# A change to a kernel

A Trainium2 kernel in raw Bass. Each change is traced through the code before it is run; then its result is given, and at the end why.

## The inputs

From the reference program:

~~~python
D_MODEL = 1024
BATCH = 1
SEQ = 128
DEPTH = 2
DEC_BATCH = 1
DEC_SEQ = 512
PAST_LEN = 128
GRID_W = 64
ROPE_BASE = 10000.0
NORM_EPS = 1e-6
NEG_INF = -1e30
QBLOCK = 128
N_BRANCH = 4
BRANCH_W = 256
RET_H = 4
RET_DK = 64
RET_DV = 64
RET_CHUNK = 128
WIN_HQ = 4
WIN_HKV = 2
WIN_HD = 64
WINDOW = 128
WIN_BLOCK = 128
DIFF_H = 4
DIFF_D = 32
DIFF_DV = 2 * DIFF_D
MLA_H = 4
MLA_NOPE = 64
MLA_ROPE = 32
MLA_V = 64
MLA_QRANK = 256
MLA_KVRANK = 128
D_FF = 2816
CONV_W = 3
IN_SPLITS = (RET_H * RET_DK, RET_H * RET_DK, RET_H * RET_DV, RET_H * RET_DV, WIN_HQ * WIN_HD, WIN_HKV * WIN_HD, WIN_HKV * WIN_HD, DIFF_H * 2 * DIFF_D, DIFF_H * 2 * DIFF_D, DIFF_H * DIFF_DV, MLA_QRANK, MLA_KVRANK, MLA_ROPE)
IN_WIDTH = sum(IN_SPLITS)
kernel_name = 'hybrid_diffusion_step'
~~~

The reference program's inputs, by name, type and shape:

~~~text
x_prompt: float32 [1, 128, 1024]
x_sample: float32 [1, 512, 1024]
state_ret: float32 [1, 2, 2, 4, 64, 64]
cache_win_k: float32 [1, 2, 128, 2, 64]
cache_win_v: float32 [1, 2, 128, 2, 64]
cache_diff_k: float32 [1, 2, 128, 4, 64]
cache_diff_v: float32 [1, 2, 128, 4, 64]
cache_mla_ckv: float32 [1, 2, 128, 128]
cache_mla_krope: float32 [1, 2, 128, 32]
c: float32 [1, 1024]
c_ctx: float32 [1024]
w_mod: float32 [2, 1024, 6144]
b_mod: float32 [2, 6144]
g_mix: float32 [2, 1024]
w_in: float32 [2, 1024, 2720]
ret_decay: float32 [2, 2, 4]
win_sink: float32 [2, 4]
diff_lambda: float32 [2, 4, 32]
g_diff: float32 [2, 64]
g_mla_q: float32 [2, 256]
w_mla_uq: float32 [2, 256, 384]
g_mla_kv: float32 [2, 128]
w_mla_ukv: float32 [2, 128, 512]
w_branch: float32 [2, 4, 256, 1024]
w_gate: float32 [2, 1024, 4096]
b_gate: float32 [2, 4096]
w_out: float32 [2, 1024, 1024]
g_ffn: float32 [2, 1024]
w_up: float32 [2, 1024, 5632]
b_up: float32 [2, 5632]
w_conv: float32 [2, 3, 5632]
b_conv: float32 [2, 5632]
w_down: float32 [2, 2816, 1024]
g_final: float32 [1024]
~~~

## The kernel

This version passes the check below. Parts that the changes do not touch are left out, as marked.

~~~python
import math
from contextlib import ExitStack
import numpy as np
import concourse.bass as bass
from concourse import mybir
F32 = mybir.dt.float32
F32R = mybir.dt.float32r
ACT = mybir.ActivationFunctionType
ALU = mybir.AluOpType
AX = mybir.AxisListType
P = 128
D = 1024
KD = D // P
DEPTH = 2
CTX = 128
LAT = 512
TOK = CTX + LAT
T = TOK // P
NL = LAT // P
HALF = TOK // 2
# ... lines 21 to 26 left out
FFT = D_FF // P
BW = 256
# ... lines 29 to 31 left out
BANK = 512
# ... lines 33 to 55 left out
    at, where = 0, {}
# ... lines 57 to 112 left out
for a, (br, t, h) in enumerate(HEADS):
# ... lines 114 to 118 left out
    n, at = br - 1, 8 + 5 * (br - 1)
# ... lines 120 to 141 left out
for br in (1, 2, 3):
    FILLS += ([("gate", 16)] if br == 2 else []) + [item for step in FILL[br] for item in step]
FILL_BANK = {("gate", c): 7 for c in list(range(EARLY)) + [16]}
for br in (1, 2, 3):
# ... lines 146 to 148 left out
    return next(i for i, step in enumerate(FILL[br]) if ("gate", 16 * (br - 1) + 4 * mp + 3) in step)
ROUND_AT = {1: (8, 21)}
for br in (2, 3):
# ... lines 152 to 164 left out
def build(nc, a, outs):
# ... lines 166 to 168 left out
    with ctx:
        slab = nc.alloc_sbuf_tensor("slab", [P, (nc.sbuf_usable_end - 1344) // 4], F32)
        top = [1536]
        def at(name, shape, dtype=F32, offset=None):
            size = int(np.prod(shape[1:])) * 4
            if offset is None:
                offset = top[0]
                top[0] += (size + 31) // 32 * 32
            assert offset + size <= nc.sbuf_usable_end - 64, (name, offset + size)
            return nc.alloc_sbuf_tensor_at(name, shape, dtype, offset=offset)
# ... lines 179 to 184 left out
        ones = at("ones", [P, P])
# ... lines 186 to 192 left out
        state0 = at("state0", [P, 2, 2, 64])
# ... lines 194 to 205 left out
        st5 = at("st5", [P, 4, 20])
        stat = at("stat", [P, 7, 8])
        eps_c = at("eps_c", [P, 1])
        token = at("token", [P, 1])
        BASE = (top[0] + 31) // 32 * 32
        Z0, Z1, TMP, PR, PTR, OR, FM, OTR = (BASE + b for b in (0, 10240, 20480, 26624, 36864, 41984, 47104, 69632))
# ... lines 212 to 214 left out
        sq_q = at("sq_q", [P, T, BW], offset=FM + 15488)
        z_mq = at("z_mq", [P, T, 384], offset=Z1)
        v_mla = at("v_mla", [P, T + 1, BW], offset=Z0 + T * 160 * 4)
# ... lines 218 to 224 stand in the diff
        probs_x = at("probs_x", [P, 2, TOK], offset=FM + 15488)
        probs_t = at("probs_t", [P, 2, T, P], offset=PTR)
# ... lines 227 to 233 stand in the diff
        qdec = at("qdec", [P, 4, P], offset=FM + 12288)
        kd = at("kd", [P, 2, 8, 64], offset=FM + 14336)
        states = at("states", [P, 2, NL, 2, 64], offset=FM + 18432)
        st_dec = at("st_dec", [P, 2, 4, P], offset=PR)
        q_dec = at("q_dec", [P, 2, 4, P], offset=PR + 4096)
        state_c = at("state_c", [P, 4, 64], offset=PR + 8192)
        wq_t, wk_t = at("wq_t", [P, 2, TOK], offset=FM), at("wk_t", [P, 2, KEYS], offset=FM + 5120)
        dq_t, dk_t = at("dq_t", [P, 2, TOK], offset=FM), at("dk_t", [P, 2, KEYS], offset=FM + 5120)
        mq_t, mk_t = at("mq_t", [P, 4, TOK], offset=FM), at("mk_t", [P, 4, KEYS], offset=FM + 10240)
        cq_t, ckv_t = at("cq_t", [P, 2, TOK], offset=PR), at("ckv_t", [P, KEYS], offset=PR + 5120)
        o_t = [at("o_t0", [P, 2, TOK], offset=OTR), at("o_t1", [P, 2, TOK], offset=OR)]
# ... lines 245 to 274 left out
        ident = c("ident")
        ps = ctx.enter_context(nc.psum_tensor("ps", [P, 8 * BANK], F32))
        def state_of(r, n):
            return state0[:, r] if n == (0, NL - 1)[r] else states[:, r, n]
        def bank(b, lo=0, hi=BANK):
            return ps[:, b * BANK + lo:b * BANK + hi]
# ... lines 281 to 284 left out
        def tok2(b):
            return ps[:, b * BANK:(b + 2) * BANK].rearrange("p (a n) -> p a n", a=2)[:, :, 0:HALF]
        def two(ap):
            return ap.rearrange("p (a n) -> p a n", a=2)
        BMOD, GMIX, GFFN, BGATE, BUP, BCONV, GDIFF, WCONV = 0, 48, 56, 64, 96, 140, 184, (185, 229, 273)
        class Signal:
            def __init__(self, name, per_layer=1):
                self.sem, self.per = ctx.enter_context(nc.semaphore(name)), per_layer
# ... lines 293 to 308 left out
        z_mm, z_done = Signal("in_product", 6 * T), Signal("z_ready", 6 * T)
# ... lines 310 to 315 left out
        kdec_done, dmask_done = Signal("key_decay_ready"), Signal("decay_mask_ready")
        rt_mm, rt_done = Signal("ret_transposed", T), Signal("ret_qk_ready", T)
        kd_done, u_mm = Signal("keys_decayed", T), Signal("state_products", T)
# ... lines 319 to 327 stand in the diff
        norm_done = Signal("probs_normed", N_HEADS)
        pt_mm, pt_done = Signal("probs_transposed", N_HEADS), Signal("probs_t_ready", N_HEADS)
        pv_mm, oev_done = Signal("pv_product", N_HEADS // 2), Signal("heads_out", 3 * T)
# ... lines 331 to 343 left out
        vstep, vstart = Signal("vector_step"), Signal("vector_start")
        def counts(li):
            def now(sig, k):
                assert k > 0
                return li * sig.per + k
# ... lines 349 to 397 left out
        TAIL = 6 * BANK + 256
# ... lines 399 to 413 left out
        def unit_source(kind, i, li):
# ... lines 415 to 430 left out
            if kind == "up":
                src = a["w_up"][one].rearrange("l (k p) (s f) -> p (l k) s f", p=P, s=2)
# ... lines 433 to 462 left out
        def _(sp):
# ... lines 464 to 468 left out
            for li in range(DEPTH):
# ... lines 470 to 502 left out
                for u, (kind, i, _) in enumerate(UNITS):
                    src, k, n = unit_source(kind, i, li)
# ... lines 505 to 534 left out
        def _(pe):
            mm, tr = nc.tensor.matmul, nc.tensor.transpose
            pe.wait_ge(start_loaded.sem, 80)
            tr(bank(7, 0, 16), crow[:, :], ident[0:16, 0:16]).then_inc(cond_t.sem, 1)
# ... lines 539 to 548 left out
            for li in range(DEPTH):
# ... lines 550 to 584 left out
                def token_sums(i):
                    pe.wait_ge(ss_done[i].sem, now(ss_done[i], 1))
                    for t in range(T):
                        last = mm(bank(4, t, t + 1), ss[:, t * P:(t + 1) * P], ones[:, 0:1], start=True, stop=True)
                    last.then_inc(ss_mm.sem, 1)
                def spread_rstd(i):
                    pe.wait_ge(diag_done.sem, now(diag_done, i + 1))
# ... lines 592 to 598 stand in the diff
                        steps = [(k4, t) for k4 in range(4) for t in range(T)] if half == 0 else \
                            [(k4, t) for t in range(T) for k4 in range(4)]
                        for k4, t in steps:
                            k = 4 * half + k4
                            if g == 0 and t == 0:
                                pe.wait_ge(h_done.sem, now(h_done, k + 1))
                            b = (base + t) % 8
                            if k == 0 and g in (1, 4) and b < 2:
                                pe.wait_ge(z_done.sem, now(z_done, T * (g - 1) + b + 1))
                            if k == 0 and g == 5:
                                pe.wait_ge(z_done.sem, now(z_done, 3 * T + b + 1 if b < 5 else 4 * T + b - 4))
                            for q, (xi, wi) in enumerate(((0, 0), (0, 1), (1, 0))):
                                last = mm(bank(b, 0, n), (h_hi, h_lo)[xi][:, k, t * P:(t + 1) * P], w_hl[wi][:, k4, :],
# ... lines 612 to 624 stand in the diff
                    cols = slice(half * HALF, half * HALF + HALF)
                    for k in range(KD):
                        last = product3([bank(FILL_BANK[("gate", q)], 0, HALF)], w_hl, lambda w: w[:, k, m % 2 * P:(m % 2 + 1) * P], (h_hi[:, k, cols], h_lo[:, k, cols]),
# ... lines 628 to 641 left out
                def attention(br):
                    head0 = 4 * T * (br - 1)
                    for i in range(STEPS):
# ... lines 645 to 688 left out
                        if LAG <= i < 4 * T + LAG:
# ... lines 690 to 698 left out
                            for j in range(nb):
                                at_ = ps[:, TAIL:TAIL + P] if j == 4 else bank(pt_bank(br, a_), j * P, j * P + P)
# ... lines 701 to 719 left out
                pe.wait_ge(z_done.sem, now(z_done, T + 3))
                fill(("gate", 0))
                for t in range(T):
                    pe.wait_ge(z_done.sem, now(z_done, t + 1))
                    if t >= 2:
                        pe.wait_ge(rt_done.sem, now(rt_done, t - 1))
                    else:
                        pe.wait_ge(z_done.sem, now(z_done, t + 3))
                    for j in range(4):
                        last = tr(bank(2 + t % 2, j * P, j * P + P), z[0][:, t, j * P:(j + 1) * P], ident)
                    last.then_inc(rt_mm.sem, 1)
                fill(("gate", 1))
# ... lines 732 to 737 stand in the diff
                            last = mm(ps[p0:p0 + 64, (4 + t // 2) * BANK + c0:(4 + t // 2) * BANK + c0 + 64], kd[:, t % 2, 4 * r + h, :],
                                      z[1][:, t, 64 * h:64 * h + 64], start=True, stop=True)
                    last.then_inc(u_mm.sem, 1)
                fill(("gate", 2))
                for i in range(T + 1):
                    if i < T:
# ... lines 744 to 747 left out
                        for odd in range(2):
                            for j in range(2):
                                last = mm(bank(2 * (t % 2) + odd, j * P, j * P + P), rqk[64 * odd:64 * odd + 64, 2 + j, t * P:(t + 1) * P],
# ... lines 751 to 784 stand in the diff
                            src = z[0][:, t, 256:384] if t < T else cache[:, 0:128]
                        else:
                            src = z[0][:, t, r * P:(r + 1) * P]
                        last = tr(bank(b, t * P, t * P + P), src, ident)
# ... lines 789 to 794 stand in the diff
                pe.wait_ge(oev_done.sem, now(oev_done, T))
                pe.wait_ge(b_read.sem, now(b_read, 16))
                pe.wait_ge(mod_done.sem, now(mod_done, 13))
                in_product(4)
                in_product(5)
                pe.wait_ge(rope_done.sem, now(rope_done, 2))
                pe.wait_ge(z_done.sem, now(z_done, 5 * T + 4))
                for r in range(4):
# ... lines 803 to 806 left out
                    for t in range(T + (r >= 2)):
                        src = z[0][:, t, r * P:(r + 1) * P] if t < T else cache[:, 256 + (r - 2) * P:256 + (r - 1) * P]
# ... lines 809 to 811 left out
                pe.wait_ge(z_done.sem, now(z_done, 6 * T))
# ... lines 813 to 840 left out
                for c2 in range(2):
                    b = slot()
                    for q in range(2):
                        for odd in range(2):
                            rows_ = slice(64 * odd, 64 * odd + 64)
# ... lines 846 to 995 left out
        def _(sc):
            act_ = nc.scalar.activation
            sc.wait_ge(cond_raw.sem, 1)
            act_(stat[:, 0:2, :].rearrange("p a b -> p (a b)"), cond[:], ACT.Sigmoid).then_inc(cond_sig.sem, 1)
            for k in range(KD):
                sc.wait_ge(xin_t.sem, k + 1)
                act_(x[:, k, :], bank(2 * (k % 3), 0, TOK), ACT.Copy).then_inc(xin_done.sem, 1)
            for li in range(DEPTH):
# ... lines 1004 to 1006 left out
                def round_unit():
# ... lines 1008 to 1015 left out
                    act_(w_hi[s % WS][:, 0:n], raw[u % RAW][:, 0:n], ACT.Copy).then_inc(hi_done.sem, 1)
# ... lines 1017 to 1029 left out
                def take_row(i):
# ... lines 1031 to 1033 left out
                    act_(mod_row[:, i % 2, :], ps[:, mod_col(i):mod_col(i) + 256], ACT.Copy).then_inc(row_done.sem, 1)
                def norm(i):
                    sc.wait_ge(ss_mm.sem, now(ss_mm, i + 1))
                    act_(st5[:, 0, 0:T], bank(4, 0, T), ACT.Sqrt, bias=eps_c[:], scale=1.0 / D).then_inc(rms_done.sem, 1)
# ... lines 1038 to 1045 left out
                    for k in range(KD):
                        sc.wait_ge(t1_done.sem, now(t1_done, 8 * i + k + 1))
                        if k >= 2:
                            sc.wait_ge(h_done.sem, now(h_done, 8 * i + k - 1))
                        for w, (c0, c1) in enumerate(((0, CTX), (CTX, TOK))):
                            ins = act_(hf[:, k % 2, c0:c1], t1[:, k % 2, c0:c1], ACT.Identity, bias=mod[:, 24 * i + k, w:w + 1],
                                       scale=scl[:, i, k, w:w + 1])
# ... lines 1053 to 1070 stand in the diff
                    if br == 2:
                        act_(o_sq[:, :, t * P:(t + 1) * P], src, ACT.Square)
                    act_(o_t[br % 2][:, :, t * P:(t + 1) * P], src, ACT.Copy).then_inc(oev_done.sem, 1)
                def load_branch(n):
# ... lines 1075 to 1085 left out
                def attention(br):
                    head0 = 4 * T * (br - 1)
                    for i in range(STEPS):
                        if i >= LAG + 4 and (i - LAG) % 4 == 0:
                            take_heads(br, (i - LAG) // 4 - 1)
                        if i < 4 * T:
# ... lines 1092 to 1094 left out
                            for m2 in range(2 if br == 2 else 1):
# ... lines 1096 to 1099 left out
                                bias = stat[:, 1, m % 8:m % 8 + 1]
                                if br == 1:
                                    act_(stat[:, 3, m % 8:m % 8 + 1], sink[:, h:h + 1], ACT.Exp, bias=bias)
                                act_(prob(m)[:, 0:nk], bank(score_bank(m), 0, nk), ACT.Exp, bias=bias, scale=SCALES[br],
                                     accum_out=stat[:, 2, m % 8:m % 8 + 1]).then_inc(exp_done.sem, 1)
                        if LAG <= i < 4 * T + LAG:
                            a_ = head0 + i - LAG
                            nk = P * len(key_blocks(br, HEADS[a_][1]))
                            sc.wait_ge(pt_mm.sem, now(pt_mm, a_ + 1))
                            if a_ >= 4:
# ... lines 1110 to 1115 stand in the diff
                            if nk > BANK:
                                ins = act_(turned(a_)[:, 4, :], ps[:, TAIL:TAIL + P], ACT.Copy)
                            ins.then_inc(pt_done.sem, 1)
# ... lines 1119 to 1145 left out
                act_(cdec[:], lgam[:, 8:12], ACT.Exp, scale=float(P)).then_inc(tab_exp.sem, 1)
# ... lines 1147 to 1151 left out
                for t in range(T):
                    sc.wait_ge(rt_mm.sem, now(rt_mm, t + 1))
                    act_(rqk[:, :, t * P:(t + 1) * P], bank(2 + t % 2).rearrange("p (j n) -> p j n", j=4), ACT.Copy)\
                        .then_inc(rt_done.sem, 1)
                take_gate(1)
                sc.wait_ge(st_out.sem, now(st_out, 1))
                for r in range(2):
# ... lines 1159 to 1188 stand in the diff
                        for half_ in range(2):
                            for g in range(2):
                                ins = act_(wk_t[64 * half_:64 * half_ + 64, g, :], ps[64 * g:64 * g + 64, 2 * BANK:2 * BANK + KEYS], ACT.Copy)
                        ins.then_inc(qk_done.sem, 1)
                    else:
                        act_(wq_t[:, r, :], bank((4, 0)[r], 0, TOK), ACT.Copy).then_inc(qk_done.sem, 1)
# ... lines 1195 to 1201 left out
                sc.wait_ge(z_done.sem, now(z_done, 4 * T))
# ... lines 1203 to 1206 left out
                sc.wait_ge(z_done.sem, now(z_done, 5 * T))
                store(o_diff_v[0, one].rearrange("l p h d -> p (l h d)"), z[1][:, 0, 0:256])
                act_(sq_q[:], z[1][:, :, 256:512], ACT.Square).then_inc(prep_act.sem, 1)
                round_unit()
                sc.wait_ge(prep_in.sem, now(prep_in, 1))
                act_(st5[:, 1, 0:T], st5[:, 0, 0:T], ACT.Sqrt, bias=eps_c[:], scale=1.0 / BW).then_inc(prep_act.sem, 1)
                take_z(5)
                sc.wait_ge(z_done.sem, now(z_done, 6 * T))
                act_(sq_kv[:], z5[:, :, 0:128], ACT.Square).then_inc(prep_act.sem, 1)
                sc.wait_ge(prep_in.sem, now(prep_in, 2))
                act_(st5[:, 1, T:2 * T], st5[:, 0, T:2 * T], ACT.Sqrt, bias=eps_c[:], scale=1.0 / P).then_inc(prep_act.sem, 1)
                for r in range(4):
# ... lines 1219 to 1221 left out
                    if r >= 2:
                        act_(dk_t[:, r - 2, :], bank((2, 4)[r - 2], 0, KEYS), ACT.Copy).then_inc(qk_done.sem, 1)
                    else:
                        act_(dq_t[:, r, :], bank((4, 0)[r], 0, TOK), ACT.Copy).then_inc(qk_done.sem, 1)
# ... lines 1226 to 1232 left out
                def take(dst, rows_, n, src=None):
# ... lines 1234 to 1236 left out
                    act_(dst, ps[0:rows_, b * BANK:b * BANK + n] if src is None else src(b), ACT.Copy).then_inc(mla_done.sem, 1)
# ... lines 1238 to 1285 left out
                for kind, j in MLP:
                    if kind == "up":
# ... lines 1288 to 1291 left out
                        for part in range(2):
                            bias = vcol[:, BUP + FFT * part + j:BUP + FFT * part + j + 1]
# ... lines 1294 to 1316 left out
        def _(ve):
            V = nc.vector
            tt, ts, stt = V.tensor_tensor, V.tensor_scalar, V.scalar_tensor_tensor
# ... lines 1320 to 1341 left out
            for li in range(DEPTH):
# ... lines 1343 to 1348 left out
                def scale(i):
# ... lines 1350 to 1384 left out
                def take_branch(q):
# ... lines 1386 to 1391 left out
                    else:
# ... lines 1393 to 1397 left out
                        tt(to, to, part, ALU.add).then_inc(acc_sum.sem, 1)
                def attention(br):
                    head0 = 4 * T * (br - 1)
                    def softmax_bias(a_, m2):
# ... lines 1402 to 1414 left out
                        V.tensor_reduce(stat[:, 0, col], bank(b, 0, nk), AX.X, ALU.max).then_inc(vstep.sem, 1)
                        ve.wait_ge(vstep.sem, step())
                        if br == 1:
                            ts(stat[:, 0, col], stat[:, 0, col], SCALES[br], sink[:, h:h + 1], ALU.mult, ALU.max).then_inc(vstep.sem, 1)
                            ve.wait_ge(vstep.sem, step())
                            ts(stat[:, 1, col], stat[:, 0, col], -1.0, None, ALU.mult).then_inc(bias_done.sem, 1)
                        else:
                            ts(stat[:, 1, col], stat[:, 0, col], -SCALES[br], None, ALU.mult).then_inc(bias_done.sem, 1)
                    def probs_normed(a_):
# ... lines 1424 to 1429 left out
                        if br == 1:
                            tt(stat[:, 5, c0:c0 + 1], den, stat[:, 3, c0:c0 + 1], ALU.add).then_inc(vstep.sem, 1)
                            ve.wait_ge(vstep.sem, step())
                            den = stat[:, 5, c0:c0 + 1]
                        V.reciprocal(rec, den).then_inc(vstep.sem, 1)
                        ve.wait_ge(vstep.sem, step())
                        p = prob(m)[:, 0:nk]
                        if br == 2:
                            p2 = prob(m + 1)[:, 0:nk]
                            ts(p2, p2, stat[:, 4, c0 + 1:c0 + 2], lam[:], ALU.mult, ALU.mult).then_inc(vstep.sem, 1)
                            ve.wait_ge(vstep.sem, step())
                            stt(p, p, stat[:, 4, c0:c0 + 1], p2, ALU.mult, ALU.add).then_inc(norm_done.sem, 1)
                        else:
                            ts(p, p, rec, None, ALU.mult).then_inc(norm_done.sem, 1)
                    for i in range(STEPS):
                        if br > 1 and 1 <= i <= 4 * T:
                            probs_normed(head0 + i - 1)
                        if i < 4 * T:
                            for m2 in range(2 if br == 2 else 1):
                                softmax_bias(head0 + i, m2)
                        if br == 1 and 1 <= i <= 4 * T:
                            probs_normed(head0 + i - 1)
                        for kind, q in filling(br, i):
                            if kind == "branch":
# ... lines 1454 to 1461 stand in the diff
                ts(vcol[:, BGATE:BGATE + 32], vcol[:, BGATE:BGATE + 32], 0.5, None, ALU.mult).then_inc(vstep.sem, 1)
                ve.wait_ge(vstep.sem, step())
                ve.wait_ge(small.sem, now(small, 16 * N_SMALL))
                for odd in range(2):
                    half_ = slice(64 * odd, 64 * odd + 64)
                    V.tensor_copy(decay[half_, 8:12], decay[half_, 0:8].rearrange("p (c e) -> p e c", e=2)[:, odd]).then_inc(vstep.sem, 1)
# ... lines 1468 to 1470 left out
                tt(dprod[:], dl[:, :, 0, :], dl[:, :, 1, :], ALU.mult).then_inc(vstep.sem, 1)
                ve.wait_ge(vstep.sem, step())
                V.tensor_reduce(dsum[:, 0:2], dprod[:], AX.X, ALU.add).then_inc(tab_arg.sem, 1)
# ... lines 1474 to 1481 left out
                ts(s2, zc, 2.0, None, ALU.add).then_inc(vstep.sem, 1)
                ve.wait_ge(vstep.sem, step())
                V.reciprocal(q_, s2).then_inc(vstep.sem, 1)
                ve.wait_ge(vstep.sem, step())
                tt(s_, zc, q_, ALU.mult).then_inc(vstep.sem, 1)
                ve.wait_ge(vstep.sem, step())
                tt(s2, s_, s_, ALU.mult).then_inc(vstep.sem, 1)
                ve.wait_ge(vstep.sem, step())
                ts(q_, s2, 1.0 / 19, None, ALU.mult).then_inc(vstep.sem, 1)
                ve.wait_ge(vstep.sem, step())
                for n in (17, 15, 13, 11, 9, 7, 5, 3):
                    stt(q_, q_, 1.0 / n, s2, ALU.add, ALU.mult).then_inc(vstep.sem, 1)
                    ve.wait_ge(vstep.sem, step())
                stt(q_, q_, 1.0, s_, ALU.add, ALU.mult).then_inc(vstep.sem, 1)
                ve.wait_ge(vstep.sem, step())
                ts(s_, decay[:], 0.0, None, ALU.min).then_inc(vstep.sem, 1)
                ve.wait_ge(vstep.sem, step())
                stt(lgam[:], q_, -2.0, s_, ALU.mult, ALU.add).then_inc(tab_arg.sem, 1)
                stt(lam[:], dsum[:, 2:3], -1.0, dsum[:, 3:4], ALU.mult, ALU.add).then_inc(vstep.sem, 1)
                ve.wait_ge(vstep.sem, step())
                tt(lam[:], lam[:], lam_init[:], ALU.subtract).then_inc(vstep.sem, 1)
                ve.wait_ge(vstep.sem, step())
                ts(one_minus[:], lam_init[:], -1.0, 1.0, ALU.mult, ALU.add).then_inc(vstep.sem, 1)
                ve.wait_ge(vstep.sem, step())
                ts(vcol[:, GDIFF:GDIFF + 1], vcol[:, GDIFF:GDIFF + 1], one_minus[:], None, ALU.mult).then_inc(vstep.sem, 1)
# ... lines 1507 to 1509 left out
                stt(decay_f[:], decay_f[:], K8, c("upf").unsqueeze(1).to_broadcast([P, 4, P]), ALU.mult, ALU.mult)
                stt(decay_b[:], decay_b[:], K8, c("upb").unsqueeze(1).to_broadcast([P, 4, P]), ALU.mult, ALU.mult).then_inc(vstep.sem, 1)
                ve.wait_ge(vstep.sem, step())
                tt(dmask[:], decay_f[:], decay_b[:], ALU.add).then_inc(vstep.sem, 1)
# ... lines 1514 to 1526 stand in the diff
                for r in range(2):
                    for n in (range(1, NL) if r == 0 else range(NL - 2, -1, -1)):
                        before, t = (n - 1, n) if r == 0 else (n + 1, n + 2)
                        for j in range(2):
                            ins = stt(states[:, r, n, j, :], state_of(r, before)[:, j, :], cdec[:, 2 * r + j:2 * r + j + 1],
                                      u_at(t, r)[:, j, :], ALU.mult, ALU.add)
                        if r == 1 and n == 0:
                            ins.then_inc(s_done.sem, 1)
# ... lines 1535 to 1537 left out
                for t in range(T):
                    ve.wait_ge(rs_mm.sem, now(rs_mm, t + 1))
                    if t >= 2:
                        ve.wait_ge(ro_mm.sem, now(ro_mm, t - 1))
                    src = ps[:, 2 * (t % 2) * BANK:(2 * (t % 2) + 2) * BANK].rearrange("p (e n) -> p e n", e=2)[:, :, 0:256]
                    tt(st_dec[:, t % 2].rearrange("p (e j) n -> p e (j n)", e=2), src, dmask[:].rearrange("p (e j) n -> p e (j n)", e=2), ALU.mult)\
                        .then_inc(rst_done.sem, 1)
# ... lines 1545 to 1568 stand in the diff
                attention(1)
                rope(z[0][:, 1:T, :].rearrange("p t (n c) -> p t n c", c=32), 16, 8, c("c8"), c("s8"),
                     rope_tmp[2][:].rearrange("p t (n c) -> p t n c", c=32),
                     lambda t: ve.wait_ge(z_done.sem, now(z_done, 3 * T + t + 1))).then_inc(rope_done.sem, 1)
                ve.wait_ge(prep_act.sem, now(prep_act, 1))
                V.tensor_reduce(st5[:, 0, 0:T], sq_q[:], AX.X, ALU.add).then_inc(prep_in.sem, 1)
                ve.wait_ge(prep_act.sem, now(prep_act, 2))
                V.reciprocal(st5[:, 0, 0:T], st5[:, 1, 0:T]).then_inc(vstep.sem, 1)
                ve.wait_ge(vstep.sem, step())
                zq, zk = z[1][:, :, 256:512], z5[:, :, 0:128]
                tt(zq, zq, st5[:, 0, 0:T].unsqueeze(2).to_broadcast([P, T, BW]), ALU.mult).then_inc(vstep.sem, 1)
# ... lines 1580 to 1582 left out
                V.tensor_reduce(st5[:, 0, T:2 * T], sq_kv[:], AX.X, ALU.add).then_inc(prep_in.sem, 1)
                ve.wait_ge(z_done.sem, now(z_done, 6 * T))
                rope(z5[:, 1:T, 128:160].unsqueeze(2), 1, 8, c("c8"), c("s8"), rope_tmp[4][:], lambda t: None)
                ve.wait_ge(prep_act.sem, now(prep_act, 4))
                V.reciprocal(st5[:, 0, T:2 * T], st5[:, 1, T:2 * T]).then_inc(vstep.sem, 1)
                ve.wait_ge(vstep.sem, step())
                tt(zk, zk, st5[:, 0, T:2 * T].unsqueeze(2).to_broadcast([P, T, P]), ALU.mult).then_inc(vstep.sem, 1)
                ve.wait_ge(vstep.sem, step())
                tt(zk, zk, g_mkv[:].unsqueeze(1).to_broadcast([P, T, P]), ALU.mult).then_inc(prep_done.sem, 1)
                attention(2)
                for c2 in range(2):
                    ve.wait_ge(mla_done.sem, now(mla_done, 4 + c2 + 1))
                    V.reciprocal(o_rms[:, c2, :], o_rms[:, c2, :]).then_inc(vstep.sem, 1)
                    ve.wait_ge(vstep.sem, step())
                    stt(o_t[0][:, c2, :], o_t[0][:, c2, :], vcol[:, GDIFF:GDIFF + 1], o_rms[:, c2, :], ALU.mult, ALU.mult).then_inc(diff_o.sem, 1)
# ... lines 1598 to 1604 left out
                for m in range(KD):
                    ve.wait_ge(gate_sig.sem, now(gate_sig, m + 1))
                    ve.wait_ge(br_mm.sem, now(br_mm, m + 1))
                    stt(two(gprod[:]), two(sig[:, m % 2, :]), 1.0, tok2(4 * (m % 2) + 2), ALU.add, ALU.mult).then_inc(gate_read.sem, 1)
                    ve.wait_ge(gate_read.sem, now(gate_read, m + 1))
                    tt(acc[:, m, :], acc[:, m, :], gprod[:], ALU.add).then_inc(mix_acc.sem, 1)
                    ve.wait_ge(mix_h.sem, now(mix_h, m + 1))
                    stt(mix_lo[:, m, :], acc[:, m, :], 0.5, mix_hi[:, m, :].bitcast(F32), ALU.mult, ALU.subtract).then_inc(mix_done.sem, 1)
                ve.wait_ge(x_loaded.sem, now(x_loaded, 16 * KD))
                def add_square(m):
                    tt((sq if m else ss)[:], x[:, m, :], x[:, m, :], ALU.mult).then_inc(vstep.sem, 1)
# ... lines 1616 to 1706 left out
~~~

## The check

Each version is built for the chip and then run in the instruction-level simulator with its race detector on. The run must end, and the outputs must be finite and agree with the reference within bounds. A version can fail by a data race, a semaphore race, a deadlock, NaN or inf, wrong values, a read of memory that it has not written, or a refusal by the build. The simulator fills memory that was never written with NaN and refuses most reads of bytes that still belong to an earlier tile.

## Change 1, to the kernel above

~~~diff
--- before.py
+++ after.py
@@ -218,7 +218,6 @@
         rope_tmp = {1: at("rope1", [P, NL, 384], offset=TMP), 2: at("rope2", [P, NL, 512], offset=PR),
                     3: at("rope3", [P, NL, 4, 32], offset=TMP), 4: at("rope4", [P, NL, 1, 32], offset=FM + 20608)}
         dprod = at("dprod", [P, 2, 32], offset=TMP + 4096)
-        post = at("post", [P, T, BW], offset=TMP)
         decay_f = at("decay_f", [P, 4, P], offset=TMP)
         decay_b = at("decay_b", [P, 4, P], offset=TMP + 2048)
         probs = at("probs", [P, 4, TOK], offset=PR)
@@ -227,7 +226,8 @@
         probs_u = {br: at(f"probs_u{br}", [P, 2, T, P], offset=o) for br, o in ((1, FM + 11264), (2, Z0), (3, Z1))}
         o_sq = at("o_sq", [P, 2, TOK], offset=Z0 + 5120)
         o_rms = at("o_rms", [P, 2, TOK], offset=PTR)
-        o_tm = at("o_tm", [P, T, BW], offset=OR)
+        ret_sq = at("ret_sq", [P, 2, TOK], offset=OR)
+        ret_g = at("ret_g", [P, 2, TOK], offset=PTR)
         sq_kv = at("sq_kv", [P, T, P], offset=PTR)
         rqk = at("rqk", [P, 4, TOK], offset=FM)
         dmask = at("dmask", [P, 4, P], offset=FM + 10240)
@@ -319,9 +319,10 @@
         st_out, s_done = Signal("context_state"), Signal("states_ready")
         rs_mm, rst_done = Signal("ret_scores", T), Signal("ret_decayed", 2 * T)
         ro_mm, ro_done = Signal("ret_out_product", T), Signal("ret_out_ready", T)
-        post_in, post_act = Signal("post_for_scalar", 2), Signal("post_by_scalar", 3)
-        ret_o, diff_o = Signal("ret_normed"), Signal("diff_normed", 2)
-        ot_mm, ot_done = Signal("o_transposed", 2), Signal("o_t_ready", 2)
+        vc_done = Signal("values_centred", T + 1)
+        rg_mm, rg_act, rg_done = Signal("ret_gate_turned", T), Signal("ret_gate_tanh", T), Signal("ret_gate_ready", T)
+        rv_mm, rv_act = Signal("ret_square_sums", 2), Signal("ret_rms", 2)
+        ret_o, diff_o = Signal("ret_normed", 2), Signal("diff_normed", 2)
         rope_done = Signal("roped", 3)
         qk_mm, qk_done = Signal("qk_transposed", 7), Signal("qk_ready", 7)
         s_mm, bias_done, exp_done = Signal("scores", N_MAPS), Signal("softmax_bias", N_MAPS), Signal("exponents", N_MAPS)
@@ -592,7 +593,7 @@
                     for t in range(T):
                         last = mm(bank(6, t * P, t * P + P), ones[:], diag[:, t, :], start=True, stop=True)
                     last.then_inc(bc_mm.sem, 1)
-                def in_product(g):
+                def in_product(g, between=None):
                     n, base = G_COLS[g][1], Z_BASE[g]
                     for half in range(2):
                         w_hl = split_unit("in", (g, half))
@@ -612,13 +613,23 @@
                                           start=k == 0 and q == 0, stop=k == KD - 1 and q == 2)
                             if k == KD - 1:
                                 last.then_inc(z_mm.sem, 1)
+                                if between and t == 0:
+                                    between(1)
                         if half == 0:
                             last.then_inc(half_mm.sem, 1)
-                def o_transposes():
-                    for c2 in range(2):
-                        for t in range(T):
-                            last = tr(bank(2 * c2, t * P, t * P + P), o_tm[:, t, c2 * P:(c2 + 1) * P], ident)
-                        last.then_inc(ot_mm.sem, 1)
+                            if between:
+                                between(0)
+                def square_sums(c2):
+                    pe.wait_ge(ro_done.sem, now(ro_done, T))
+                    pe.wait_ge(rg_done.sem, now(rg_done, T))
+                    if c2:
+                        pe.wait_ge(rv_act.sem, now(rv_act, c2))
+                    for q in range(2):
+                        for odd in range(2):
+                            rows_ = slice(64 * odd, 64 * odd + 64)
+                            last = mm(ps[rows_, (5 + q) * BANK:(5 + q) * BANK + HALF], ones[rows_, 0:64], ret_sq[rows_, c2, q * HALF:(q + 1) * HALF],
+                                      start=True, stop=True)
+                    last.then_inc(rv_mm.sem, 1)
                 def gate_chunk(q):
                     n, m, half = chunk_at(q)
                     w_hl = split_unit("gate", (n, m // 2))
@@ -732,6 +743,8 @@
                 for t in range(T):
                     pe.wait_ge(kd_done.sem, now(kd_done, t + 1))
                     pe.wait_ge(z_done.sem, now(z_done, T + t + 1))
+                    if t:
+                        pe.wait_ge(vc_done.sem, now(vc_done, 1 + t))
                     for r in range(2):
                         for h in range(4):
                             p0, c0 = 64 * (h % 2), 256 * (t % 2) + 128 * r + 64 * (h // 2)
@@ -751,34 +764,40 @@
                                           rqk[64 * odd:64 * odd + 64, j, t * P:(t + 1) * P], start=True, stop=True)
                         last.then_inc(rs_mm.sem, 1)
                     if i < T:
+                        if i:
+                            pe.wait_ge(rg_done.sem, now(rg_done, i))
+                        else:
+                            pe.wait_ge(s_done.sem, now(s_done, 1))
+                        for j in range(2):
+                            last = tr(bank(6, j * P, j * P + P), z[1][:, i, 256 + j * P:256 + (j + 1) * P], ident)
+                        last.then_inc(rg_mm.sem, 1)
                         fill(("gate", 3 + i))
                     if i:
                         t = i - 1
                         pe.wait_ge(rst_done.sem, now(rst_done, 2 * t + 2))
                         pe.wait_ge(s_done.sem, now(s_done, 1))
-                        if t:
-                            pe.wait_ge(ro_done.sem, now(ro_done, t))
-                        b = 4
-                        for odd in range(2):
-                            for j in range(2):
+                        pe.wait_ge(vc_done.sem, now(vc_done, T + 1))
+                        if t >= 2:
+                            pe.wait_ge(ro_done.sem, now(ro_done, t - 1))
+                        at_ = lambda j, odd: ps[64 * odd:64 * odd + 64, (4 + t % 2) * BANK + j * P:(4 + t % 2) * BANK + (j + 1) * P]
+                        for j in range(2):
+                            for odd in range(2):
                                 h = 2 * j + odd
-                                out = bank(b + odd, 64 * j, 64 * j + 64)
-                                last = mm(out, st_dec[:, t % 2, 2 * odd + j, :], z[1][:, t, 64 * h:64 * h + 64], start=True, stop=t == 0)
-                                for r in range(2 if t else 0):
-                                    s_at = state_of(r, t - 1)
-                                    last = mm(out, q_dec[64 * odd:64 * odd + 64, t % 2, 2 * r + j, :], s_at[64 * odd:64 * odd + 64, j, :],
+                                last = mm(at_(j, odd), z[1][:, t, 64 * h:64 * h + 64], st_dec[:, t % 2, 2 * odd + j, :], start=True, stop=t == 0)
+                            for r in range(2 if t else 0):
+                                for odd in range(2):
+                                    half_ = slice(64 * odd, 64 * odd + 64)
+                                    last = mm(at_(j, odd), state_of(r, t - 1)[half_, j, :], q_dec[half_, t % 2, 2 * r + j, :],
                                               start=False, stop=r == 1)
                         last.then_inc(ro_mm.sem, 1)
                 pe.wait_ge(ro_done.sem, now(ro_done, T))
-                in_product(2)
+                in_product(2, square_sums)
                 fill(("gate", 8))
                 pe.wait_ge(z_done.sem, now(z_done, 3 * T))
-                pe.wait_ge(ret_o.sem, now(ret_o, 1))
-                o_transposes()
                 pe.wait_ge(rope_done.sem, now(rope_done, 1))
                 for r in range(3):
-                    if r:
-                        pe.wait_ge(ot_done.sem, now(ot_done, r))
+                    if r == 0:
+                        pe.wait_ge(rv_act.sem, now(rv_act, 2))
                     b = (4, 0, 2)[r]
                     for t in range(T + (r == 2)):
                         if r == 2:
@@ -789,6 +808,7 @@
                     last.then_inc(qk_mm.sem, 1)
                 fill(("gate", 9))
                 pe.wait_ge(qk_done.sem, now(qk_done, 3))
+                pe.wait_ge(ret_o.sem, now(ret_o, 2))
                 attention(1)
                 pe.wait_ge(pt_done.sem, now(pt_done, 4 * T))
                 in_product(3)
@@ -1053,18 +1073,20 @@
                         ins.then_inc(hf_done.sem, 1)
                         sc.wait_ge(hf_done.sem, now(hf_done, 8 * i + k + 1))
                         act_(h_hi[:, k, :], hf[:, k % 2, :], ACT.Copy).then_inc(hh_done.sem, 1)
-                def take_z(g):
+                def take_z(g, tiles=range(T)):
                     n, b0 = G_COLS[g][1], Z_BASE[g]
-                    for t in range(T):
+                    for t in tiles:
                         sc.wait_ge(z_mm.sem, now(z_mm, T * g + t + 1))
                         dst = z5[:, t, :] if g == 5 else z[{1: 1, 4: 1}.get(g, 0)][:, t, :]
                         act_(dst, bank((b0 + t) % 8, 0, n), ACT.Copy).then_inc(z_done.sem, 1)
                 def store(dst, src):
                     sc.dma_start(dst, src).then_inc(cache_out.sem, 16)
-                def take_o():
-                    for c2 in range(2):
-                        sc.wait_ge(ot_mm.sem, now(ot_mm, c2 + 1))
-                        act_(o_t[0][:, c2, :], bank(2 * c2, 0, TOK), ACT.Copy).then_inc(ot_done.sem, 1)
+                def take_ret_gate(t):
+                    sc.wait_ge(rg_mm.sem, now(rg_mm, t + 1))
+                    act_(ret_g[:, :, t * P:(t + 1) * P], bank(6, 0, BW).rearrange("p (k n) -> p k n", k=2), ACT.Tanh, scale=0.5).then_inc(rg_act.sem, 1)
+                def ret_root(c2):
+                    sc.wait_ge(rv_mm.sem, now(rv_mm, c2 + 1))
+                    act_(two(ret_sq[:, c2, :]), tok2(5), ACT.Sqrt, bias=eps_c[:], scale=1.0 / 64).then_inc(rv_act.sem, 1)
                 def take_heads(br, t):
                     sc.wait_ge(pv_mm.sem, now(pv_mm, 2 * (T * (br - 1) + t + 1)))
                     src = bank(6, 0, BW).rearrange("p (k n) -> p k n", k=2)
@@ -1110,6 +1132,8 @@
                                 sc.wait_ge(pv_mm.sem, now(pv_mm, a_ // 2 - 1))
                             if br == 2 and a_ == head0 + 2:
                                 sc.wait_ge(cache_out.sem, now(cache_out, 16 * 10))
+                            if br == 1 and a_ == head0:
+                                sc.wait_ge(ret_o.sem, now(ret_o, 2))
                             if br == 3 and a_ == head0:
                                 sc.wait_ge(diff_o.sem, now(diff_o, 2))
                             ins = act_(turned(a_).rearrange("p b q -> p (b q)")[:, 0:min(nk, BANK)], bank(pt_bank(br, a_), 0, min(nk, BANK)), ACT.Copy)
@@ -1159,30 +1183,29 @@
                     for j in range(2):
                         store(o_state[0, one, r, 2 * j:2 * j + 2].rearrange("l e d v -> (l e d) v"), state_c[:, 2 * r + j, :])
                 take_gate(2)
+                take_ret_gate(0)
                 take_gate(3)
                 round_unit()
                 for t in range(T):
-                    if t + 4 < 8:
+                    if t + 1 < T:
+                        take_ret_gate(t + 1)
                         take_gate(t + 4)
                     sc.wait_ge(ro_mm.sem, now(ro_mm, t + 1))
-                    b = 4
-                    src = ps[:, b * BANK:(b + 2) * BANK].rearrange("p (e n) -> p e n", e=2)[:, :, 0:128].rearrange("p e (j d) -> p e j d", j=2)
-                    act_(o_tm[:, t, :].rearrange("p (j e d) -> p e j d", j=2, e=2), src, ACT.Copy).then_inc(ro_done.sem, 1)
+                    src = bank(4 + t % 2, 0, BW).rearrange("p (k n) -> p k n", k=2)
+                    act_(ret_sq[:, :, t * P:(t + 1) * P], src, ACT.Square)
+                    act_(o_t[0][:, :, t * P:(t + 1) * P], src, ACT.Copy).then_inc(ro_done.sem, 1)
                     if t == 3:
                         round_unit()
-                sc.wait_ge(post_in.sem, now(post_in, 1))
-                act_(o_tm[:], post[:], ACT.Square).then_inc(post_act.sem, 1)
-                sc.wait_ge(post_in.sem, now(post_in, 2))
-                act_(st5[:, 3, :], st5[:, 2, :], ACT.Sqrt, bias=eps_c[:], scale=1.0 / 64).then_inc(post_act.sem, 1)
-                act_(o_tm[:], z[1][:, :, 256:512], ACT.Sigmoid).then_inc(post_act.sem, 1)
+                ret_root(0)
                 round_unit()
-                take_z(2)
+                take_z(2, range(1))
+                ret_root(1)
+                take_z(2, range(1, T))
                 round_unit()
                 sc.wait_ge(z_done.sem, now(z_done, 3 * T))
                 store(o_win_k[0, one].rearrange("l p h d -> p (l h d)"), z[0][:, 0, 256:384])
                 store(o_win_v[0, one].rearrange("l p h d -> p (l h d)"), z[0][:, 0, 384:512])
                 take_gate(8)
-                take_o()
                 for r in range(3):
                     sc.wait_ge(qk_mm.sem, now(qk_mm, r + 1))
                     if r == 2:
@@ -1454,8 +1477,6 @@
                                 take_branch(q)
                             if kind == "mod_row":
                                 take_mod(q)
-                heads = lambda ap: ap.rearrange("p t (h d) -> p (t h) d", h=4)
-                wide20 = lambda ap: ap.unsqueeze(2).to_broadcast([P, 20, 64])
                 ve.wait_ge(vec_t.sem, now(vec_t, 1))
                 V.tensor_copy(vcol[:], bank(0, 0, 317)).then_inc(vec_done.sem, 1)
                 ve.wait_ge(vec_done.sem, now(vec_done, 1))
@@ -1514,13 +1535,30 @@
                 ve.wait_ge(vstep.sem, step())
                 ts(kdec[:], kdec[:], K8, None, ALU.mult).then_inc(vstep.sem, 1)
                 ve.wait_ge(vstep.sem, step())
-                for t in range(T):
+                def centre(ap, n):
+                    V.tensor_reduce(st5[:, 0, 0:n], ap, AX.X, ALU.add).then_inc(vstep.sem, 1)
+                    ve.wait_ge(vstep.sem, step())
+                    ts(st5[:, 1, 0:n], st5[:, 0, 0:n], 1.0 / 64, None, ALU.mult).then_inc(vstep.sem, 1)
+                    ve.wait_ge(vstep.sem, step())
+                    tt(ap, ap, st5[:, 1, 0:n].unsqueeze(2).to_broadcast([P, n, 64]), ALU.subtract).then_inc(vc_done.sem, 1)
+                def centre_values(t):
+                    ve.wait_ge(z_done.sem, now(z_done, T + t + 1))
+                    centre(z[1][:, t, 0:256].rearrange("p (h d) -> p h d", h=4), 4)
+                def keys_decayed(t):
                     ve.wait_ge(z_done.sem, now(z_done, t + 1))
                     if t >= 2:
                         ve.wait_ge(u_mm.sem, now(u_mm, t - 1))
                     tt(kd[:, t % 2].rearrange("p (r h) d -> p r h d", r=2),
                        z[0][:, t, 256:512].rearrange("p (h d) -> p h d", h=4).unsqueeze(1).to_broadcast([P, 2, 4, 64]),
                        kdec[:].unsqueeze(3).to_broadcast([P, 2, 4, 64]), ALU.mult).then_inc(kd_done.sem, 1)
+                keys_decayed(0)
+                keys_decayed(1)
+                centre(state0[:].rearrange("p r j d -> p (r j) d"), 4)
+                for t in range(1, T):
+                    centre_values(t)
+                for t in range(2, T):
+                    keys_decayed(t)
+                centre_values(0)
                 u_at = lambda t, r: bank(4 + t // 2, 256 * (t % 2) + 128 * r, 256 * (t % 2) + 128 * r + 128).rearrange("p (j d) -> p j d", j=2)
                 ve.wait_ge(u_mm.sem, now(u_mm, T))
                 V.tensor_copy(state_c[:].rearrange("p c d -> p (c d)"), bank(4, 0, 256)).then_inc(st_out.sem, 1)
@@ -1545,24 +1583,16 @@
                     ve.wait_ge(rt_done.sem, now(rt_done, t + 1))
                     tt(q_dec[:, t % 2].rearrange("p (r j) n -> p r j n", r=2), rqk[:, 0:2, t * P:(t + 1) * P].unsqueeze(1).to_broadcast([P, 2, 2, P]),
                        qdec[:].rearrange("p (r j) n -> p r j n", r=2), ALU.mult).then_inc(rst_done.sem, 1)
-                ve.wait_ge(ro_done.sem, now(ro_done, T))
-                V.tensor_reduce(st5[:, 0, :], heads(o_tm[:]), AX.X, ALU.add).then_inc(vstep.sem, 1)
-                ve.wait_ge(vstep.sem, step())
-                ts(st5[:, 1, :], st5[:, 0, :], 1.0 / 64, None, ALU.mult).then_inc(vstep.sem, 1)
-                ve.wait_ge(vstep.sem, step())
-                tt(heads(post[:]), heads(o_tm[:]), wide20(st5[:, 1, :]), ALU.subtract).then_inc(post_in.sem, 1)
-                ve.wait_ge(post_act.sem, now(post_act, 1))
-                V.tensor_reduce(st5[:, 2, :], heads(o_tm[:]), AX.X, ALU.add).then_inc(post_in.sem, 1)
-                ve.wait_ge(post_act.sem, now(post_act, 2))
-                V.reciprocal(st5[:, 0, :], st5[:, 3, :]).then_inc(vstep.sem, 1)
-                ve.wait_ge(vstep.sem, step())
-                tt(heads(post[:]), heads(post[:]), wide20(st5[:, 0, :]), ALU.mult).then_inc(vstep.sem, 1)
-                ve.wait_ge(vstep.sem, step())
-                tt(post[:], post[:], z[1][:, :, 256:512], ALU.mult).then_inc(vstep.sem, 1)
-                ve.wait_ge(vstep.sem, step())
-                ve.wait_ge(post_act.sem, now(post_act, 3))
-                tt(o_tm[:], post[:], o_tm[:], ALU.mult).then_inc(ret_o.sem, 1)
-                ve.wait_ge(ret_o.sem, now(ret_o, 1))
+                    ve.wait_ge(rg_act.sem, now(rg_act, t + 1))
+                    stt(ret_g[:, :, t * P:(t + 1) * P], ret_g[:, :, t * P:(t + 1) * P], 1.0, bank(6, 0, BW).rearrange("p (k n) -> p k n", k=2),
+                        ALU.add, ALU.mult).then_inc(rg_done.sem, 1)
+                for c2 in range(2):
+                    ve.wait_ge(rv_act.sem, now(rv_act, c2 + 1))
+                    V.reciprocal(ret_sq[:, c2, :], ret_sq[:, c2, :]).then_inc(vstep.sem, 1)
+                    ve.wait_ge(vstep.sem, step())
+                    tt(ret_g[:, c2, :], ret_g[:, c2, :], ret_sq[:, c2, :], ALU.mult).then_inc(vstep.sem, 1)
+                    ve.wait_ge(vstep.sem, step())
+                    stt(o_t[0][:, c2, :], o_t[0][:, c2, :], 0.5, ret_g[:, c2, :], ALU.mult, ALU.mult).then_inc(ret_o.sem, 1)
                 rope(z[0][:, 1:T, 0:384].rearrange("p t (n c) -> p t n c", c=64), 6, 16, c("c16"), c("s16"),
                      rope_tmp[1][:].rearrange("p t (n c) -> p t n c", c=64),
                      lambda t: ve.wait_ge(z_done.sem, now(z_done, 2 * T + t + 1))).then_inc(rope_done.sem, 1)
~~~

### Trace

1. The diff, hunk by hunk.
- Layout: `post` (TMP) and `o_tm` (OR) go; `ret_sq` (OR) and `ret_g` (PTR) come, each 2·640·4 = 5120 B.
- Signals: `post_*` and `ot_*` go; `vc_done` (6 per layer), `rg_mm/act/done` (5), `rv_mm/act` (2) come; `ret_o` becomes 2.
- PE: `in_product` takes a callback; `square_sums` (banks 5, 6) replaces `o_transposes`.
- PE state products: a `vc_done` wait for t ≥ 1.
- PE output loop: gate transposes into bank 6; output products turned, into bank 4 + t%2.
- PE query/key: the first r waits on `rv_act`; a `ret_o` wait precedes `attention(1)`.
- ScalarE: partial `take_z`, `take_ret_gate`, `ret_root`, a `ret_o` wait in attention, Square and Copy of each output.
- VectorE: helpers removed; centring of `state0` and values; gate product; in-place normalisation of `o_t[0]`.

2. Algebra. Output is linear in values and state, so centring both over the 64 value columns centres the output. Does this corrupt the stored context state? `u_mm` for t = 0 has no `vc_done` wait and should use raw values. VectorE runs `keys_decayed(2)`, which waits `u_mm` ≥ 1, before `centre_values(0)`. So z[1][:,0] is overwritten only after that product, and bank(4,0,256) holds the raw state. Closed.

3. `vc_done` counts. `state0` gives 1, tiles 1 to 4 give 2 to 5, tile 0 gives 6. PE at t = 1 waits 2 (tile 1 done), t = 4 waits 5; the output waits T+1 = 6. Does the order lock? VectorE does keys 0 and 1, then centring to tile 4 (`z_done` 10), then keys 2 (`u_mm` 1). Of VectorE's counts, PE's product 0 needs only `kd_done` 1; product 1 needs `kd_done` 2 and `vc_done` 2; product 2 needs `kd_done` 3, whose `u_mm` wait is met. No cycle.

4. `centre` itself. `tensor_reduce` to `st5[:,0]`, wait, `ts` to `st5[:,1]`, wait, `tt`. The next `centre` writes `st5[:,1]` while the earlier `tt` has only incremented `vc_done`: is that a write over a live read? The Trainium skill's VectorE page says an op drains before the next starts; its warning concerns stale read-after-write, not this overwrite, and a reduce with a completed wait stands between. VectorE's later read of `state0` follows `u_mm` T, whose producer waited `vc_done` 5, so it is covered. The `state0` load: the passing code reads it right after line 1526, with only `vstep`, `z_done` and `u_mm` waits from line 1514 on, so its load wait lies earlier (`small` is waited there).

5. Bank 6. The state product for t = 4 sits at bank 6, columns 0 to 255, exactly where the gate transpose writes. At i = 0 PE waits `s_done`, signalled by the last `stt` over the state products, which comes after the ones that read bank 6. For i = 1..4 it waits `rg_done` i, after VectorE's read. VectorE waits `rg_act` t+1, so ACT and VectorE never read the bank together. Closed.

6. Output loop by hand. i = 0: scores 0, gate 0, fill 3. ScalarE takes gate chunk 2, return gate 0, chunk 3, then return gate 1. VectorE t = 0 needs `rs_mm` 1, `rg_act` 1; gives `rst_done` 2 and `rg_done` 1. i = 1: scores 1, `rg_done` 1, gate 1, fill 4, output 0. ScalarE takes chunk 4, then `ro_mm` 1. i = 3: `rg_done` 3 needs VectorE t = 2 with `ro_mm` 1, already issued; output 2 needs `ro_done` 1. i = 4: `rg_done` 4 needs VectorE t = 3 with `ro_mm` 2 (issued at i = 2) and return gate 3, taken after `ro_mm` 2. i = 5: output 4 into bank 4 needs `ro_done` 3. Nothing waits forward. The waits inside `fill` and lines 744 to 747 are left out.

7. Output products. lhsT is values [128, 64], rhs `st_dec` [128, 128]; out is 64 rows from 64·odd, 128 columns: heads transposed. Does a second `start=True` in the bank destroy open sums? The skill's PSUM page says it clears the bank's bits over the written quadrants. j = 0 finishes both r before j = 1 starts, and the two odds use different quadrants. Data stays. State lhsT and `q_dec` both occupy partitions 64·odd, K = 64. Legal.

8. `square_sums`. ones[rows, 0:64] against `ret_sq` [64, 320]: per-head sums replicated over 64 rows, banks 5 and 6, N = 320 ≤ 512. Bank 5 was read by output 3 (`ro_done` 5 waited), bank 6 by the last gate (`rg_done` 5 waited). Row tiles 0 and 64 write different quadrants. Do they hit `in_product(2)`'s open groups? `Z_BASE` is left out; the printed wait formulas fit groups of five at 0 or 5, and base 0 would give banks 0 to 4. This cannot be settled by a printed line, and nothing printed shows an overlap.

9. Interleave of roots. After half 0 PE issues sums 0; ScalarE's `ret_root(0)` gives `rv_act` 1, then rounds, then takes tile 0 of group 2 (`z_mm` 11). PE finishes tile 0 in half 1, increments, then sums 1 waits `rv_act` 1. `ret_root(1)` waits `rv_mm` 2, then tiles 1 to 4. Does `round_unit` now come too late? It sits after a wait on half 0 only, still before any `take_z(2)`. `ret_root(0)` overwrites only the c2 = 0 square plane, already summed. No lock.

10. Normalisation. VectorE's gate product precedes `rg_done` 5, which PE waits before the sums, so `rv_act` covers `ret_g`; `ro_done` 5 covers `o_t[0]`. Value: (tanh(g/2)+1)·g·0.5 is g·sigmoid(g), times 1/sqrt(sum/64 + eps). The 0.5 appears once. Each reciprocal and product has its wait. One PSUM input in the gate `stt`; legal.

11. Aliases. `ret_sq` shares OR with `o_t[1]`; `ret_g` shares PTR with `probs_t`. PE waits `ret_o` 2 before attention, and ScalarE waits it at `a_ == head0` before the first turned write; head stores follow. `state_c` ends at PR+10240 = PTR, so no overlap. `o_t[0]` is now written earlier than before; a tenant of OTR in the left-out layout lines cannot be excluded, and none is printed. PE's branch read follows `ret_o` 2; what ScalarE's `load_branch` touches is left out.

12. Bank 4/5 for r = 0 of the query transposes: `rv_act` 2 and `z_done` 15 both come first. Banks 0 to 3 are freed by `z_done` 15; the removed `ot_done` waits guarded only the removed transposes.

13. Weighing: no fault follows from printed lines. The riskiest access is the gate transpose into bank 6 over state products, closed by `pe.wait_ge(s_done.sem, now(s_done, 1))`. Residual doubt lies in `Z_BASE` and the earlier use of OTR. The forecast is a pass.

Verdict before the run: it passes the check (chance of passing: 83 in 100).

### Result

The version passed the check. It also gave the right result on a Trainium2 chip.

## Why change 1 passed

A near version failed with a data race:

~~~text
PsumBankConflict: PSUM bank conflict (core 0): PE WRITE(ps) and the earlier DVE READ(ps) both use PSUM bank 6, partitions 0-31, and nothing orders them: the earlier instruction is DVE instruction #131 and engine PE is only synchronized with DVE instructions through #130.
[cut]
~~~

From that version to this one:

~~~diff
--- before.py
+++ after.py
@@ -622,4 +622,5 @@
                 def square_sums(c2):
                     pe.wait_ge(ro_done.sem, now(ro_done, T))
+                    pe.wait_ge(rg_done.sem, now(rg_done, T))
                     if c2:
                         pe.wait_ge(rv_act.sem, now(rv_act, c2))
~~~

The delicate place is the reuse of PSUM bank 6. `square_sums` writes `(5 + q) * BANK`, so its q = 1 products land in bank 6. That bank last held the turned gate of tile 4, which VectorE reads in the `stt` over `bank(6, 0, BW)` that ends in `rg_done`.

Earlier PE waits stop short of that read. The output loop waits `rg_done` only for i = 1 to 4, so up to 4. Its last `rst_done` wait is 2·4 + 2 = 10, the `q_dec` product directly before the tile 4 `stt`. `ro_done` T comes from ScalarE, which does not wait for that `stt`. The line that closes the gap is `pe.wait_ge(rg_done.sem, now(rg_done, T))` in `square_sums`.

The near version lacks only that line. Its message sets a PE write to bank 6 against DVE instruction #131, with PE synchronized through #130. Likely #130 is the tile 4 `q_dec` product and #131 the `stt`. The message names neither.

The rule is the PSUM page's: two engines must not use one bank and quadrant at once. The message reports the missing order. The near version was not run on a chip.

The trace in hindsight. The forecast was right. Step 8 decided it: it paired bank 6 with "`rg_done` 5 waited". Step 13 ranked the `s_done` wait as the riskiest closure, while the near run broke at the `rg_done` wait.

Step 11 is false: "`state_c` ends at PR+10240". Its shape [P, 4, 64] is 1024 B from PR+8192, so it ends at PR+9216; PTR is PR+10240, and the no-overlap finding stands.

Step 4 is false: "an op drains before the next starts". The VectorE page adds that an op that is not held starts earlier.

Steps 4, 6, 8, 9 and 11 leaned on left-out lines (the `state0` load, `fill`, `Z_BASE`, `round_unit`, OTR tenants, `load_branch`). The passing run shows no fault from these there.

To carry over. When new matmuls reuse a PSUM bank that another engine reads in a per-tile loop, check that the writer waits for the last tile's read, because the loop's own waits may end one tile short and a neighbouring signal may stop one instruction earlier.
